# A change to a kernel

A Trainium2 kernel in Tile. Each change is traced through the code before it is run; then its result is given, and at the end why.

## The inputs

From the reference program:

~~~python
D_MODEL = 1024
BATCH = 1
SEQ = 1024
DEPTH = 2
PLE_DIM = 256
D_FF = 4 * D_MODEL
N_EVEN = (DEPTH + 1) // 2
N_ODD = DEPTH // 2
EPS = 1e-6
DIFF_DH = 64
DIFF_HEADS = D_MODEL // 256
DIFF_WIDTH = DIFF_HEADS * 2 * DIFF_DH
SWA_DH = 64
SWA_WIDTH = D_MODEL - DIFF_WIDTH
SWA_HEADS = SWA_WIDTH // SWA_DH
DILATED_CONFIGS = ((128, 1), (512, 4), (2048, 16))
Q_BLOCK = 128
SSM_GROUP_CH = 16
SSM_STATE = 64
SSM_WIDTH = D_MODEL // 2
SSM_GROUPS = SSM_WIDTH // SSM_GROUP_CH
CONV_WIDTH = D_MODEL - SSM_WIDTH
CONV_K = 3
EVEN_IN = 3 * DIFF_WIDTH + 3 * SWA_WIDTH
ODD_IN = SSM_WIDTH + 3 * CONV_WIDTH
kernel_name = 'hybrid_diffattn_dilated_s5_shortconv_trunk'
~~~

The reference program's inputs, by name, type and shape:

~~~text
x: float32 [1, 1024, 1024]
p: float32 [2, 1, 1024, 256]
norm_mix: float32 [2, 1024]
norm_mlp: float32 [2, 1024]
norm_ple: float32 [2, 1024]
w_mlp_in: float32 [2, 1024, 4096]
w_mlp_out: float32 [2, 4096, 1024]
w_ple_proj: float32 [2, 256, 1024]
w_ple_gate: float32 [2, 1024, 1024]
attn_w_in: float32 [1, 1024, 3072]
attn_w_out: float32 [1, 1024, 1024]
diff_lq1: float32 [1, 64]
diff_lk1: float32 [1, 64]
diff_lq2: float32 [1, 64]
diff_lk2: float32 [1, 64]
diff_sub_gain: float32 [1, 128]
rc_w_in: float32 [1, 1024, 2048]
rc_w_out: float32 [1, 1024, 1024]
ssm_lambda_re: float32 [1, 32, 64]
ssm_lambda_im: float32 [1, 32, 64]
ssm_log_dt: float32 [1, 32]
ssm_b_re: float32 [1, 32, 64, 16]
ssm_b_im: float32 [1, 32, 64, 16]
ssm_c_re: float32 [1, 32, 16, 64]
ssm_c_im: float32 [1, 32, 16, 64]
ssm_d: float32 [1, 32, 16]
ssm_w_glu: float32 [1, 512, 512]
conv_w: float32 [1, 3, 512]
norm_final: float32 [1024]
~~~

## The kernel

This version passes the check below. Parts that the changes do not touch are left out, as marked.

~~~python
# ... lines 1 to 6 stand in the diff
from contextlib import ExitStack
F32 = mybir.dt.float32
F32R = mybir.dt.float32r
BF16 = mybir.dt.bfloat16
I32 = mybir.dt.int32
AF = mybir.ActivationFunctionType
# ... lines 13 to 15 left out
LEFT, RIGHT = "left", "right"
P = 128
T = 1024
H = 512
D = 1024
KB = D // P
FB = 32
EPS = 1e-6
NEG = -1e30
class Weave:
    def __init__(self, fill, ratio):
        self.fill, self.ratio = fill, ratio
        self.lanes = {}
        self.now = self.main = self.filled = 0.0
    def add(self, lane, wait, f):
        self.lanes.setdefault(lane, []).append((self.now + wait, f))
    def fill_one(self):
        c = next(self.fill, None)
        if c is None:
            return False
        self.now += c
        self.filled += c
        return True
    def drain(self, until):
        while not until():
            heads = sorted((l[0][0], n) for n, l in self.lanes.items() if l)
            due = heads and heads[0][0] <= self.now
            if (not due or self.filled < self.main) and self.fill_one():
                continue
            lane = heads[0][1]
            _, f = self.lanes[lane].pop(0)
            t0 = self.now
            c = f()
            self.now = t0 + c
            self.main += c * self.ratio
    def finish(self):
        while self.fill_one():
            pass
class Trunk:
    def __init__(self, tc, A):
# ... lines 56 to 62 stand in the diff
        self.nc.vector.tensor_tensor(out, full, hi.bitcast(F32), ALU.subtract)
    def wtile(self, src, keep=None):
        raw = self.wp.tile([P, 1024], F32, tag="wr", bufs=2, name="wr")
        self.nc.sync.dma_start(raw, src)
        pool, n = (keep, KB - 3) if keep else (self.wp, 3)
        h = pool.tile([P, 1024], F32R, tag="wh", bufs=n, name="wh")
        l = pool.tile([P, 1024], F32R, tag="wl", bufs=n, name="wl")
        self.hi(h, raw)
        self.post(("a", 1024))
        self.weng.tensor_tensor(l, raw, h.bitcast(F32), ALU.subtract)
        return h, l
    def mm3(self, ps, L, R, first, last):
        mm = self.nc.tensor.matmul
        mm(ps, L[0], R[0], start=first, stop=False)
        mm(ps, L[0], R[1], start=False, stop=False)
        mm(ps, L[1], R[0], start=False, stop=last)
    def bank(self, w=H):
        pool = self.mp
        if self.mx is not None:
            pool = self.mp if self.bn % 8 < 2 else self.mx
            self.bn += 1
        t = pool.tile([P, 512], F32, tag="mm", name="mm")
        return t[:, :w]
    def stat_add(self, acc, h, first, pool):
        nc = self.nc
        if first:
            nc.scalar.activation(acc, h, AF.Square)
        else:
# ... lines 91 to 97 stand in the diff
        self.hi(ah, acc)
        self.lo(al, acc, ah)
        def sums(ps):
            nc.tensor.matmul(ps, self.ones, ah, start=True, stop=False)
            nc.tensor.matmul(ps, self.ones, al, start=False, stop=True)
        return self.rstd_of(sums, pool, width, tags2, bank or self.bank)
    def rstd_sum(self, accs, pool, width, tags, bank=None):
        def sums(ps):
            for a in accs:
                self.nc.tensor.matmul(ps, self.ones.bitcast(F32), a, start=a is accs[0], stop=a is accs[-1])
        return self.rstd_of(sums, pool, width, tags, bank or self.bank)
    def rstd_of(self, sums, pool, width, tags2, bank):
        nc = self.nc
        def fin(out, n_mean, eps, eng=nc.vector):
            ps = bank(width)
            sums(ps)
            v = pool.tile([P, width], F32, tag=tags2[0], bufs=tags2[2], name="rs_v")
            t = pool.tile([P, width], F32, tag=tags2[1], bufs=tags2[2], name="rs_t")
            nc.vector.tensor_scalar(v, ps, 1.0 / n_mean, eps, ALU.mult, ALU.add)
            nc.scalar.activation(t, v, AF.Ln)
            nc.scalar.activation(out, t, AF.Exp, scale=-0.5)
            eng.tensor_tensor(t, out, out, ALU.mult)
            if eng is nc.vector:
                eng.scalar_tensor_tensor(t, t, -0.5, v, ALU.mult, ALU.mult)
                eng.scalar_tensor_tensor(out, t, 1.5, out, ALU.add, ALU.mult)
            else:
                eng.tensor_tensor(t, t, v, ALU.mult)
                eng.tensor_scalar(t, t, -0.5, 1.5, ALU.mult, ALU.add)
# ... lines 126 to 132 stand in the diff
        self.hi(a, h, scale=g)
        self.nc.vector.scalar_tensor_tensor(b, h, g, a.bitcast(F32), ALU.mult, ALU.subtract)
        return a, b
    def gain(self, i, k):
        return self.gains[:, i * KB + k : i * KB + k + 1]
    def run(self):
        tc, nc, A = self.tc, self.nc, self.A
        pool = tc.tile_pool
        with pool(name="w", bufs=1, side=LEFT) as self.wp, \
# ... lines 142 to 150 left out
            xp = nxt.enter_context(pool(name="xs0", bufs=1, side=LEFT))
            for l in range(2):
                if l == 0:
                    self.attention(xp)
                with pool(name=f"md{l}", bufs=6, space=PSUM, reuse_waits="tile") as self.mx, ExitStack() as rs:
                    self.bn = 0
                    if l == 1:
                        self.recurrent(xp)
                    xq = rs.enter_context(pool(name=f"xq{l}", bufs=1, side=RIGHT, reuse_waits="tile"))
                    hs = ExitStack()
                    hp = hs.enter_context(pool(name=f"h{l}", bufs=1, side=RIGHT, reuse_waits="tile"))
                    self.ss = ExitStack()
                    sp = self.ss.enter_context(pool(name=f"st{l}", bufs=1, side=RIGHT, reuse_waits="tile"))
                    h, xs, st = self.out_proj(l, xp, hp, xq, sp)
                    nxt.close()
                    with pool(name=f"hid{l}", bufs=1, side=LEFT, reuse_waits="tile") as dp:
                        xs, st = self.mlp(l, h, xs, st, dp, hp, xq)
                    hs.close()
                    nxt = ExitStack()
                    xp = nxt.enter_context(pool(name=f"xs{l + 1}", bufs=1, side=LEFT, reuse_waits="tile"))
                    tp = rs.enter_context(pool(name=f"pl{l}", bufs=1, side=RIGHT, reuse_waits="tile"))
                    if l == 0:
                        self.ple(l, xs, st, tp, xp)
                    else:
                        self.ple_last(xs, st, tp, xp)
# ... lines 176 to 179 left out
    def consts(self):
        nc, A, cp = self.nc, self.A, self.cp
# ... lines 182 to 185 left out
        self.ones = cp.tile([P, P], F32R, name="ones")
        self.hi(self.ones, o)
        self.gains = cp.tile([P, 7 * KB], F32, name="gains")
        nc.sync.dma_start(self.gains, A["gains"])
    def dram(self):
        dp = self.dp
        self.y_d = [[dp.tile([P, T], F32, name=f"y{k}{s}") for s in "hl"] for k in range(KB)]
        self.pp_d = [[dp.tile([P, T], F32, name=f"pp{l}{m}") for m in range(KB)] for l in range(2)]
        self.s5_d = [[dp.tile([P, 512], F32, name=f"s5_{q}_{j}") for j in range(8)] for q in range(8)]
# ... lines 195 to 197 left out
    def chains(self, jobs, kbs):
        ps = [self.bank() for _ in jobs]
        for k in kbs:
            for (w, xs, col, n), b in zip(jobs, ps):
                s = slice(n * H, n * H + H)
                wk = col(k)
                self.mm3(b, (wk[0], wk[1]), (xs[k][0][:, s], xs[k][1][:, s]), k == kbs[0], k == kbs[-1])
# ... lines 205 to 208 left out
    def blocks(self, src, xs, count, kbs, out, lead=2, split=None, pre=()):
        m = 0
        while m < count:
            g = lead if m == 0 else 1
            ws = [pre[m + j] if m + j < len(pre) else self.wtile(src[m + j]) for j in range(g)]
            if m == 0 and split:
                jobs = [(w, self.cols(w), n, self.bank()) for w in ws for n in range(2)]
                for part in (kbs[:split], kbs[split:]):
                    for w, col, n, b in jobs:
                        s = slice(n * H, n * H + H)
                        for k in part:
                            self.mm3(b, col(k), (xs[k][0][:, s], xs[k][1][:, s]), k == kbs[0], k == kbs[-1])
                for j, (_, _, n, b) in enumerate(jobs):
                    out(j // 2, n, b)
                m += g
                continue
            jobs = [(w, xs, self.cols(w), n) for w in ws for n in range(2)]
# ... lines 226 to 228 left out
            else:
                for j, b in enumerate(self.chains(jobs, kbs)):
                    out(m + j // 2, j % 2, b)
            m += g
    def stats_new(self, acc, sq):
        return {"acc": None, "at": acc, "sq": sq}
    def stat_block(self, st, h):
        nc = self.nc
        if st["acc"] is None:
            st["acc"] = st["at"][0].tile([P, T], F32, tag=st["at"][1], bufs=st["at"][2], name="acc")
            nc.scalar.activation(st["acc"], h, AF.Square)
        else:
            sq = st["sq"][0].tile([P, T], F32, tag=st["sq"][1], bufs=st["sq"][2], name="sq")
            nc.scalar.activation(sq, h, AF.Square)
            nc.vector.tensor_tensor(st["acc"], st["acc"], sq, ALU.add)
    def rstd_full(self, st, rp, pool, n_z=4):
        r = rp.tile([P, T], F32, tag="rstd", bufs=1, name="rstd")
        hs = [slice(0, H), slice(H, T)]
# ... lines 247 to 255 left out
    def out_proj(self, l, xp, hp, xq, sp):
        nc, A = self.nc, self.A
# ... lines 258 to 268 left out
        h, xs, st = {}, [], self.stats_new((sp, "acc", 1), (sp, "sq", 1) if l == 0 else (xp, "rstd", 1))
# ... lines 270 to 281 left out
        nc, A = self.nc, self.A
# ... lines 283 to 328 left out
        nc, A = self.nc, self.A
        hn, nxs, st, ld, rs = {}, [], self.stats_new((xp, "rstd", 1), (tp, "sq", 1)), {}, []
# ... lines 331 to 352 left out
        self.st1, self.xs = st, nxs
    def ple_last(self, xs, st0, tp, wp):
        nc, A = self.nc, self.A
        ws, r, last, sq = {}, [], [], []
# ... lines 357 to 371 left out
        for t0, n in ((0, 512), (512, 256), (768, 256)):
            s = slice(t0, t0 + n)
            hn, acc = [], tp.tile([P, H], F32, tag="acc", bufs=2, name="acc")[:, :n]
            done, gate = {}, {}
# ... lines 376 to 386 left out
            def add(m):
# ... lines 388 to 392 left out
                else:
                    sq.append(tp.tile([P, H], F32, tag="sq", bufs=3, name="sq")[:, :n])
# ... lines 395 to 399 left out
            pps = []
            for m in range(KB):
                pps.append(tp.tile([P, H], F32, tag="pp", bufs=3, name="pp")[:, :n])
# ... lines 403 to 479 left out
        nc, A, tc = self.nc, self.A, self.tc
# ... lines 481 to 487 left out
                return pr.tile([P, G], dt, name="tiny", tag="tiny", bufs=13)
# ... lines 489 to 571 left out
    def s5_quad(self, q, pr, pw, rv, cr, ci, rot, sgn, nsgn):
        nc, A = self.nc, self.A
# ... lines 574 to 609 left out
        ct, st = big("ct"), big("st")
# ... lines 611 to 613 left out
        for j in range(7):
# ... lines 615 to 617 left out
            lo, hi = slice(0, n), slice(n, 2 * n)
# ... lines 619 to 627 left out
        def later():
# ... lines 629 to 632 left out
            kp = self.bank()
# ... lines 634 to 650 left out
        tc, nc, A = self.tc, self.nc, self.A
# ... lines 652 to 684 left out
    def rc_run(self):
        nc, A, ap = self.nc, self.A, self.ap
        v = nc.vector
        zt = lambda n="z": ap.tile([P, H], F32, name=n, tag="z", bufs=10)
        state = {}
        def load(q):
            state[q] = [ap.tile([P, 512], F32R if j < 6 else F32, name=f"s{j}", tag=f"s{j}", bufs=2) for j in range(8)]
# ... lines 692 to 694 left out
        self.rT = self.cp.tile([P, 8], F32, name="rT1")
        def rt():
            ps = self.bank(8)
            for t in range(8):
                nc.tensor.matmul(ps[:, t : t + 1], self.st1["acc"][:, t * P : t * P + P], self.ones[:, 0:1].bitcast(F32), start=True, stop=True)
# ... lines 700 to 707 left out
        def uproj(sb, outer=False):
# ... lines 709 to 711 left out
            def mm(ps, t, k):
# ... lines 713 to 738 left out
        def conv(cb):
# ... lines 740 to 765 left out
            for n in range(2):
                o = n * H
                acc = zt("cacc")
# ... lines 769 to 777 left out
        def fillers():
            yield from uproj(1)
            state["u1"] = True
            for cb in range(4):
                yield from conv(cb)
        load(0)
        for _ in uproj(0, True):
            pass
# ... lines 786 to 789 left out
        def quad(q):
            box = {}
            def f_t():
# ... lines 793 to 795 left out
                ps = self.bank()
# ... lines 797 to 800 left out
                self.hi(box["u"][0], ps)
                self.lo(box["u"][1], ps, box["u"][0])
                wv.add("s", 3.6, f_s)
                return 0.43
            def f_s():
                Mh, Ml, Gh, Gl, Ch, Cl, ct, st = state[q]
                uh, ul = box["u"]
                ps = self.bank()
                for g in range(4):
                    c = slice(g * P, g * P + P)
                    self.mm3(ps[:, c], (Gh[:, c], Gl[:, c]), (uh[:, c], ul[:, c]), True, True)
                S, t2 = zt("S"), zt("t2")
                tp, bt = slice(0, 64), slice(64, 128)
                v.tensor_tensor(S, ps, ct, ALU.mult)
                v.tensor_tensor(t2[tp], ps[bt], st[bt], ALU.mult)
                v.tensor_tensor(t2[bt], ps[tp], st[tp], ALU.mult)
                v.tensor_tensor(S, S, t2, ALU.add)
                X = zt("X")
                for g in range(4):
                    c = slice(g * P, g * P + P)
                    v.tensor_tensor_scan(X[:, c], self.dec[:, 4 * q + g : 4 * q + g + 1].to_broadcast([P, P]), S[:, c], 0.0, ALU.mult, ALU.add)
                t3, Y = zt("t3"), zt("Y")
                k3 = lambda a, r=slice(0, P): a[r].rearrange("p (g k) -> p g k", g=4)[:, :, 0:127]
                y3 = Y.rearrange("p (g k) -> p g k", g=4)
                v.memset(y3[:, :, 0:1], 0.0)
                v.tensor_tensor(k3(t3, tp), k3(X, bt), k3(st, bt), ALU.mult)
                v.tensor_tensor(k3(t3, bt), k3(X, tp), k3(st, tp), ALU.mult)
                v.tensor_tensor(k3(X), k3(X), k3(ct), ALU.mult)
                v.tensor_tensor(y3[:, :, 1:128], k3(X), k3(t3), ALU.subtract)
                box["x"] = [ap.tile([P, H], F32R, name="xc", tag=t, bufs=2) for t in ("xch", "xcl")]
                self.hi(box["x"][0], Y)
                self.lo(box["x"][1], Y, box["x"][0])
                wv.add("y", 14.5, f_y)
                return 1.27
            def f_y():
                Mh, Ml, Gh, Gl, Ch, Cl, ct, st = state.pop(q)
                uh, ul = box["u"]
                xh, xl = box["x"]
                ps = self.bank()
                for g in range(4):
                    c = slice(g * P, g * P + P)
                    self.mm3(ps[:, c], (uh[:, c], ul[:, c]), (Mh[:, c], Ml[:, c]), True, False)
                    self.mm3(ps[:, c], (xh[:, c], xl[:, c]), (Ch[:, c], Cl[:, c]), False, True)
                if q % 2 == 0:
                    state["Y"] = ap.tile([P, T], F32, name="Ya", tag="Ya", bufs=1)
                Ya = state["Y"]
                o = Ya.rearrange("p (t h g c) -> p h g t c", t=8, h=2, c=16)[:, q % 2]
                nc.scalar.copy(o, ps.rearrange("p (g t c) -> p g t c", g=4, c=16))
# ... lines 849 to 851 left out
            def f_g():
                Ya, b = state["Y"], q // 2
                for n in range(2):
                    ps = self.bank()
# ... lines 856 to 859 left out
                    nc.scalar.activation(a, ps, AF.Square)
                    v.tensor_scalar(a, a, 0.044715, 1.0, ALU.mult, ALU.add)
                    v.tensor_tensor(c, a, ps, ALU.mult)
                    nc.scalar.activation(c, c, AF.Sigmoid, scale=2.0 * math.sqrt(2.0 / math.pi))
                    v.tensor_tensor(c, c, ps, ALU.mult)
                    gh, gl = [ap.tile([P, H], F32R, name="gg", tag="z", bufs=10) for _ in range(2)]
                    self.hi(gh, c)
                    self.lo(gl, c, gh)
                    s = slice(n * H, n * H + H)
# ... lines 869 to 872 left out
        for q in range(8):
            if q == 4:
                while "u1" not in state:
# ... lines 876 to 878 left out
        wv.drain(lambda: not any(wv.lanes.values()))
        wv.finish()
    def attention(self, xp):
        tc, nc, A = self.tc, self.nc, self.A
# ... lines 883 to 928 stand in the diff
        yield 0.0
        for m in range(KB):
            if m == 2:
                w2 = self.wtile(A["w_pp"][2 * l + 1])
            ww = w if m < 4 else w2
            for n in range(2):
                s = slice(n * H, (n + 1) * H)
                b = self.bank()
                for k in range(2):
                    c = slice(k * 512 + (m % 4) * P, k * 512 + (m % 4) * P + P)
# ... lines 939 to 957 stand in the diff
        e = cp.tile([P, 2], F32, name="lexp")
        nc.scalar.activation(e, s, AF.Exp)
        self.nlam = cp.tile([P, 1], F32, name="nlam")
        lam_init = 0.8 - 0.6 * math.exp(-0.3 * 0)
        nc.vector.tensor_tensor(self.nlam, e[:, 1:2], e[:, 0:1], ALU.subtract)
# ... lines 963 to 966 left out
    def qk_out(self, i, which, n, ps):
        nc, ap = self.nc, self.ap
        d = self.qkt.setdefault(i, {})
        if which not in d:
            d[which] = [ap.tile([P, T], F32R, name=f"{which}{c}", tag=f"{which}{c}", bufs=2) for c in range(2)]
# ... lines 972 to 984 stand in the diff
            dst = d[which][c]
            nc.sync.dma_start(dst[me, t].bitcast(F32), h[me].bitcast(F32))
            nc.sync.dma_start(dst[ot, t].bitcast(F32), (h if which == "q" else l)[me].bitcast(F32))
    def qk(self, i):
        w1 = self.wtile(self.A["w_in0"][2 * i + 1])
        yield 0.0
        for which in "kq":
            w = w1
            for n in range(2):
                if n and which == "k":
                    w1 = self.wtile(self.A["w_in0"][2 * i])
                ps = self.bank()
                for k in range(KB):
                    c, s = slice(k * P, k * P + P), slice(n * H, n * H + H)
                    self.mm3(ps, (w[0][:, c], w[1][:, c]), (self.xs[k][0][:, s], self.xs[k][1][:, s]), k == 0, k == KB - 1)
                    if k < KB - 1:
# ... lines 1001 to 1016 stand in the diff
        yield 0.0
        nh = 2 if vc < 2 else 4
        for tb in range(8):
            ps = self.bank(256)
            for k in range(KB):
                c = slice((k % 4) * 256, (k % 4) * 256 + 256)
                s = slice(tb * P, tb * P + P)
                self.mm3(ps, (self.xs[k][0][:, s], self.xs[k][1][:, s]), (w[k // 4][0][:, c], w[k // 4][1][:, c]), k == 0, k == KB - 1)
                if k % 2 and k < KB - 1:
                    yield 0.65
# ... lines 1027 to 1053 stand in the diff
                next(gens[n])
        def step():
            while state["n"] < len(fill):
                n = state["n"]
                prime(n)
                if not may(fill[n]):
                    return None
                c = next(gens[n], None)
                if c is not None:
                    prime(n + 1)
                    return c
                done.add(fill[n])
                state["n"] += 1
            return None
        steps = [(i, qp) for i in range(8) for qp in range(4)]
        ratio = [1.3, 1.3, 1.3, 1.2, 1.1, 1.1, 1.1, 1.1]
# ... lines 1070 to 1076 stand in the diff
                at = max(at + 0.13, free[e]) + (0.1 + n / 1200 if e == "a" else 0.07 + n / 960)
                free[e] = at
            return at
        def urgent(at, *chain):
            for e, n in chain:
                c = 0.1 + n / 1200 if e == "a" else 0.07 + n / 960
                at = max(at + 0.13, min(free[e], at + 0.13 + HW)) + c
                free[e] = max(free[e] + c, at)
# ... lines 1085 to 1091 stand in the diff
            t["now"] += c
            t["fill"] += c
            return True
        def run_one(lane):
            due, i, f = lanes[lane].pop(0)
            t["now"] = max(t["now"], due())
            c = f()
            t["now"] += c
            t["main"] += c * ratio[i]
        def s_task(u):
            i, c, qb, st = u
            w = (qb + 1) * P
            def when():
                if t["maps"] == self.n_maps or ("qk", i) not in done:
                    return None
                return banks["S"][0 if w <= 512 else 1]
            def f():
                cost = self.emit_s(u, live)
                t["maps"] += 1
                at = t["now"]
                for n in range(0, w, 512):
                    k = min(512, w - n)
                    at += 2 * k / 2400
                    e = post(at, ("d", k))
                    take("S", e)
                e = post(e, ("a", w))
                if i < 4 and c:
                    self.combine(u, live)
                    t["maps"] -= 1
                    e = post(e, ("d", 1), ("d", 1), ("d", w))
                if c or i >= 4:
                    sdone[st, c, qb] = e + 0.13
                if qb == 7 and c:
                    state["s"] = i + 1
                return cost
            return when, i, f
        def t_tasks(st, c):
            i, qp = st
            box = {}
# ... lines 1131 to 1137 stand in the diff
                    if kp == 0:
                        box["maps"] = [live.pop((i, c or 0, qb)) for qb in (2 * qp, 2 * qp + 1)]
                    u = self.trans(box["maps"], qp, kp)
                    wd = 384 if kp == qp else 512
                    at = urgent(t["now"] + 0.43, ("a", wd), ("d", wd)) + 0.13
                    take("tp", at)
                    t["th"] += 1
                    lanes["pv"].append(((lambda: max(at, banks["o"][0] if kp == 0 else 0.0)), i, mk_pv(kp, u)))
                    if kp == qp:
# ... lines 1147 to 1149 left out
            def mk_pv(kp, u):
                def f():
                    if kp == 0:
                        box["o"] = self.o_half()
                    self.pvu(i, c or 0, qp, kp, u, box["o"])
                    t["th"] -= 1
                    cost = 0.64 if i < 4 else 0.43
                    if kp == qp:
# ... lines 1158 to 1169 stand in the diff
                        if qp == 3 and c != 0:
                            state["pv"] = i
                    return cost
                return f
            return [mk_t(kp) for kp in range(qp + 1)]
        def add_u(e, i, f):
            def u():
                nxt = f()
                at = t["now"] + 0.25
                if nxt:
                    at = post(at, *[("d", 2)] * 3, ("a", 2), ("a", 2), *[("d", 2)] * 4)
                    add_u(at, i, nxt)
                else:
                    at = post(at, ("d", 256))
                    post(at, ("a", 256), ("d", 256))
                take("S", at)
                return 0.25
            lanes["u"].append(((lambda: max(e + 0.13, banks["S"][0])), i, u))
        for st in steps:
            lanes["s"] += [s_task(u) for u in self.s_units(st)]
# ... lines 1190 to 1195 stand in the diff
            if (lane is None or t["fill"] < t["main"] - 2.0) and fill_step():
                continue
# ... lines 1198 to 1212 stand in the diff
        return [(i, c, qb, st) for qb in qbs for c in range(2)] if i < 4 else [(i, c, qb, st) for c in range(2) for qb in qbs]
    def emit_s(self, u, live):
        nc, ap = self.nc, self.ap
        i, c, qb, st = u
        if live.setdefault("tab", -1) < i // 4:
            live["tab"] = i // 4
            self.tab = ap.tile([P, T], F32, name="tab", tag="tab", bufs=1)
            nc.sync.dma_start(self.tab, self.A["tab"][i // 4])
        qk = self.qkt[i]
        w = (qb + 1) * P
        q = slice(qb * P, qb * P + P)
        me = slice(64 * c, 64 * c + 64)
        pt = ap.tile([P, T], F32, name="p", tag="p", bufs=self.n_maps)
        m = 3e38
        for n in range((w + 511) // 512):
            k = slice(n * 512, min(w, n * 512 + 512))
            S = self.sp.tile([P, 512], F32, name="S", tag="S")[:, : k.stop - k.start]
            nc.tensor.matmul(S, qk["q"][c][:, q], qk["k"][c][:, k], start=True, stop=False)
            nc.tensor.matmul(S, qk["ql"][me, q], qk["k"][c][me, k], start=False, stop=True)
            m2 = ap.tile([P, 1], F32, name="m", tag="m", bufs=6)
            nc.vector.tensor_tensor_reduce(pt[:, k], S, self.tab[:, T - w + k.start : T - w + k.stop], -0.125, m, ALU.add, ALU.min, m2)
            m = m2
        if c == 0 and qb % 2 == 0:
            live[st, "den"] = ap.tile([P, 4], F32, name="den", tag="den", bufs=6)
        den = live[st, "den"][:, 2 * (qb % 2) + c : 2 * (qb % 2) + c + 1]
        nc.scalar.activation(pt[:, :w], pt[:, :w], AF.Exp, bias=m, scale=-1.0, accum_out=den)
        live[i, c, qb] = pt
        return max(0.21, w * 0.00084)
    def combine(self, u, live):
        nc = self.nc
        i, c, qb, st = u
        w = (qb + 1) * P
        d0, d1 = [live[st, "den"][:, 2 * (qb % 2) + j : 2 * (qb % 2) + j + 1] for j in range(2)]
        p0, p1 = live[i, 0, qb], live.pop((i, 1, qb))
# ... lines 1247 to 1250 left out
    def trans(self, maps, qp, kp):
        nc, ap = self.nc, self.ap
        tps = self.tp.tile([P, 512], F32, name="tp", tag="tp", bufs=2)
        spans = []
        for kb in (2 * kp, 2 * kp + 1):
            off = (kb % 2) * 256
            js = (0, 1) if 2 * qp >= kb else (1,)
            for n, j in enumerate(js):
# ... lines 1259 to 1266 stand in the diff
        return th, tl, spans
    def pvu(self, i, c, qp, kp, unit, o):
        nc = self.nc
        th, tl, spans = unit
        for kb, off, n in spans:
            q = slice(off, off + n)
            oq = o[:, 256 - n : 256]
            first, fin = kb == 0, kb == 2 * qp + 1
            v = self.vt[i // 2, kb]
            if i < 4:
                h0 = (i % 2) * 256
                self.mm3(oq, (v[:, h0 : h0 + 128], v[:, h0 + 128 : h0 + 256]), (th[:, q], tl[:, q]), first, fin)
            else:
                h0 = ((i % 2) * 2 + c) * 128
                vv = v[:, h0 : h0 + 128]
                nc.tensor.matmul(oq, vv, th[:, q], start=first, stop=False)
                nc.tensor.matmul(oq, vv, tl[:, q], start=False, stop=fin)
    def out_a(self, st, o, live):
        nc, ap = self.nc, self.ap
# ... lines 1286 to 1295 stand in the diff
                nc.tensor.matmul(ps[:, j : j + 1], sq[:, j * P : j * P + P], self.ones[:, 0:1].bitcast(F32), start=True, stop=True)
            rd, x, y, f = tiny("rd"), tiny("vx"), tiny("vy"), tiny("vf")
            v.reciprocal(rd, den)
            v.tensor_tensor(x, ps[:, 0:2], rd, ALU.mult)
            v.tensor_tensor(x, x, rd, ALU.mult)
            v.tensor_scalar(x, x, 1.0 / P, 1e-5, ALU.mult, ALU.add)
            nc.scalar.activation(y, x, AF.Ln)
            nc.scalar.activation(f, y, AF.Exp, scale=-0.5)
            v.tensor_tensor(y, f, f, ALU.mult)
            v.scalar_tensor_tensor(y, y, -0.5, x, ALU.mult, ALU.mult)
            v.scalar_tensor_tensor(f, y, 1.5, f, ALU.add, ALU.mult)
# ... lines 1307 to 1313 stand in the diff
        return sums
    def out_b(self, st, c, o, live):
# ... lines 1316 to 1332 stand in the diff
            v.tensor_tensor(y, y, ps, ALU.mult)
            self.y_out(st, y)
        return scale
    def spread(self, fs):
        ps = self.sp.tile([P, 512], F32, name="S", tag="S")[:, :256]
        for j, f in enumerate(fs):
            self.nc.tensor.matmul(ps[:, j * P : j * P + P], f, self.ident, start=True, stop=True)
        return ps
    def y_out(self, st, y):
# ... lines 1342 to 1345 left out
        self.hi(yh, y)
        self.lo(yl, y, yh)
        s = slice(qp * 256, qp * 256 + 256)
# ... lines 1349 to 1353 left out
def host(I):
# ... lines 1355 to 1357 left out
    A = {}
    A["xT"] = c(f("x")[0].T).reshape(KB, P, T)
# ... lines 1360 to 1363 left out
    qk = []
    for i in range(8):
        q0 = (0 if i < 4 else 1536) + (i % 4) * P
        qk += [w[:, q0 : q0 + P], w[:, q0 + 512 : q0 + 512 + P]]
    A["w_in0"] = c(np.stack([mtiles(b)[0] for b in qk]))
    v = []
    for vc in range(4):
        v0 = (1024 if vc < 2 else 2560) + (vc % 2) * 256
        v.append(w[:, v0 : v0 + 256].reshape(2, 4, P, 256).transpose(0, 2, 1, 3).reshape(2, P, 1024))
# ... lines 1373 to 1376 left out
    tb = np.where((d >= 0) & (cnt > 0), 8.0 * np.log(np.maximum(cnt, 1)), NEG)
    A["tab"] = np.stack([ta, tb]).astype(np.float32)
# ... lines 1379 to 1384 left out
    gb, gc, xt = [mtiles(w[:, 512 + j * 512 : 1024 + j * 512]) for j in range(3)]
    A["w_c"] = c(np.stack([x[j] for j in range(4) for x in (gc, xt, gb)]))
# ... lines 1387 to 1395 left out
    A["sgn"] = np.concatenate([-np.ones((64, 1)), np.ones((64, 1))]).astype(np.float32)
# ... lines 1397 to 1400 left out
    A["lqk"] = c(np.broadcast_to(l, (P, 256)))
    A["sub_gain"] = c(f("diff_sub_gain")[0].reshape(P, 1))
    return A
def kernel(**inputs):
# ... lines 1405 to 1409 left out
    A = {n: nc.dram_tensor(n, a.shape, mybir.dt.from_np(a.dtype), kind="ExternalInput").ap() for n, a in arrays.items()}
# ... lines 1411 to 1414 left out
    y = got.reshape(D, 8, P).transpose(2, 1, 0).reshape(1, T, D)
    return np.ascontiguousarray(y)
~~~

## The check

Each version is built for the chip and then run in the instruction-level simulator with its race detector on. The run must end, and the outputs must be finite and agree with the reference within bounds. A version can fail by a data race, a semaphore race, a deadlock, NaN or inf, wrong values, a read of memory that it has not written, or a refusal by the build. The simulator fills memory that was never written with NaN and refuses most reads of bytes that still belong to an earlier tile. Tile gives a tile its slot at its first write; tiles of one tag take their slots in the order in which the code first writes them, while other ready work may be reordered; a deadlock over slots is found when the kernel is built. The race detector takes semaphore waits and drains, with what follows from them, as order. Queue order serves between TensorE's matmuls and transposes, except in the row-tile case below; on another engine it does not order a compute instruction's write after an earlier compute instruction's read, whatever the distance. It also counts as data races, when nothing orders them, two engines on one PSUM bank and 32-partition quadrant, reads included; two matmuls from different row tiles of one tiling mode into one bank and quadrant; and two Pool instructions in which different Q7 cores both read or both write the same 16 partitions, the cores being counted from each operand's start partition. A wait on an engine's compute instruction covers its earlier compute instructions. Most reads of SBUF or PSUM bytes last written under another tensor's name are refused, padding included.

## Change 1, to the kernel above

~~~diff
--- before.py
+++ after.py
@@ -1,6 +1,6 @@
 import math
-PRIO=('pv','u','t','s');HW=0.6;NM=7
-EPSW=0.0
+PRIO=('t','pv','s','u');HW=0.6;NM=6;TH=2;PP0=1;YB=1
+EPSW=-0.3
 import concourse.bass as bass
 import concourse.tile as tile
 from concourse import mybir
@@ -56,7 +56,8 @@
         self.tc, self.nc, self.A = tc, tc.nc, A
         self.mx = None
         self.n_maps = NM
-        self.post = lambda *chain: None
+        self.post = self.chained = lambda *chain: None
+        self.new = False
     def hi(self, out, in_, scale=1.0):
         self.nc.scalar.activation(out, in_, AF.Copy, scale=scale)
     def lo(self, out, full, hi):
@@ -91,7 +92,7 @@
             sq = pool.tile([P, acc.shape[1]], F32, tag="p", bufs=self.n_maps, name="sq")
             nc.scalar.activation(sq, h, AF.Square)
             nc.vector.tensor_tensor(acc, acc, sq, ALU.add)
-    def rstd_split(self, acc, pool, width, tags, tags2=("z", "z", 3), bank=None):
+    def rstd_split(self, acc, pool, width, tags, tags2=("z", "z", 4), bank=None):
         nc = self.nc
         ah = pool.tile([P, width], F32R, tag=tags[0], bufs=tags[2], name="rs_a")
         al = pool.tile([P, width], F32R, tag=tags[1], bufs=tags[2], name="rs_b")
@@ -126,7 +127,7 @@
                 eng.tensor_tensor(out, t, out, ALU.mult)
         return fin
     def rstd(self, out, acc, pool, width, n_mean, eps):
-        self.rstd_split(acc, pool, width, ("th", "tl", 2))(out, n_mean, eps)
+        self.rstd_split(acc, pool, width, ("th", "tl", TH))(out, n_mean, eps)
     def xsplit(self, h, g, xp):
         a = xp.tile([P, T], F32R, tag="xh", bufs=KB, name="xh")
         b = xp.tile([P, T], F32R, tag="xl", bufs=KB, name="xl")
@@ -883,46 +884,77 @@
         with tc.tile_pool(name="at", bufs=1, side=RIGHT) as self.ap, \
              tc.tile_pool(name="sps", bufs=3, space=PSUM) as self.sp, \
              tc.tile_pool(name="tps", bufs=1, space=PSUM) as self.tp:
-            self.at_start(xp)
+            self.o2, self.on = None, 0
+            v0 = self.at_start(xp)
             self.weng = nc.gpsimd
-            self.at_run()
+            self.at_run(v0)
             self.weng = nc.vector
     def at_start(self, xp):
         nc, A, ap = self.nc, self.A, self.ap
-        pps = self.ple_proj(0, ["p"] * 4)
-        for _ in range(12):
-            next(pps)
-        hs = [slice(0, H), slice(H, T)]
-        xt = [ap.tile([P, T], F32, name="x", tag=("q0", "q1", "k0", "k1")[k % 4], bufs=2) for k in range(KB)]
-        acc = [ap.tile([P, H], F32, name="acc", tag="p", bufs=self.n_maps) for s in hs]
-        for n, s in enumerate(hs):
-            for k in range(KB):
-                nc.sync.dma_start(xt[k][:, s], A["xT"][k][:, s])
-                self.stat_add(acc[n], xt[k][:, s], k == 0, ap)
-        self.w0 = {x: self.wtile(self.A["w_in0"][x == "k"]) for x in "qk"}
-        r = ap.tile([P, T], F32, name="rstd", tag="p", bufs=self.n_maps)
+        v = nc.vector
+        w = {}
         self.xs = [[xp.tile([P, T], F32R, tag=t, bufs=KB, name=t) for t in ("xh", "xl")] for k in range(KB)]
-        for n, s in enumerate(hs):
-            for _ in range(10):
-                next(pps, None)
-            self.rstd(r[:, s], acc[n], ap, H, D, EPS)
-            for k in range(KB):
-                x = xt[k][:, s]
-                nc.vector.scalar_tensor_tensor(x, x, self.gain(0, k), r[:, s], ALU.mult, ALU.mult)
-                self.hi(self.xs[k][0][:, s], x)
-                self.lo(self.xs[k][1][:, s], x, self.xs[k][0][:, s])
-        for _ in pps:
-            pass
+        ps = {(x, n): (self.sp.tile([P, 512], F32, name="S", tag="S") if x == "k" else self.tp.tile([P, 512], F32, name="tp", tag="tp", bufs=2))
+              for x in "kq" for n in range(2)}
+        acc = [ap.tile([P, T], F32, name="acc", tag="p", bufs=self.n_maps) for _ in range(2)]
+        sq = [None, None]
+        for k in range(KB):
+            x = ap.tile([P, T], F32, name="x", tag=("q0", "q1", "k0", "k1")[k % 4], bufs=2)
+            if k == 0:
+                w["k"] = self.wtile(A["w_in0"][1])
+            nc.sync.dma_start(x, A["xT"][k])
+            if k == 0:
+                w["q"] = self.wtile(A["w_in0"][0])
+            self.hi(self.xs[k][0], x, scale=self.gain(0, k))
+            v.scalar_tensor_tensor(self.xs[k][1], x, self.gain(0, k), self.xs[k][0].bitcast(F32), ALU.mult, ALU.subtract)
+            if k < 2:
+                nc.scalar.activation(acc[k], x, AF.Square)
+            else:
+                sq = ap.tile([P, T], F32, name="sq", tag="p", bufs=self.n_maps)
+                nc.scalar.activation(sq, x, AF.Square)
+                (nc.gpsimd if k % 2 else v).tensor_tensor(acc[k % 2], acc[k % 2], sq, ALU.add)
+            c = slice(k * P, k * P + P)
+            for y in "kq":
+                for n in range(2):
+                    s = slice(n * H, n * H + H)
+                    self.mm3(ps[y, n], (w[y][0][:, c], w[y][1][:, c]), (self.xs[k][0][:, s], self.xs[k][1][:, s]), k == 0, k == KB - 1)
         self.lam()
-    def ple_proj(self, l, tags):
+        self.r0 = ap.tile([P, T], F32, name="rstd", tag="rstd", bufs=1)
+        self.rT0 = ap.tile([P, 8], F32, name="rT", tag="rT", bufs=1)
+        self.qkt, self.vt = {}, {}
+        v0 = self.vproj(0)
+        next(v0)
+        for _ in range(8):
+            next(v0)
+        self.rstd_tokens(self.rT0, acc, ap, lambda w: self.sp.tile([P, 512], F32, name="S", tag="S")[:, :w])
+        for n in range(2):
+            s = slice(n * H, n * H + H)
+            self.rstd_sum([a[:, s] for a in acc], ap, H, ("z", "z", 4), lambda w: self.o_half(H))(self.r0[:, s], D, EPS)
+            for y in "kq":
+                self.qk_out(0, y, n, ps[y, n])
+        return v0
+    def rstd_tokens(self, out, accs, pool, bank):
+        nc = self.nc
+        v = nc.vector
+        ps = bank(8)
+        for t in range(8):
+            for a in accs:
+                nc.tensor.matmul(ps[:, t : t + 1], a[:, t * P : t * P + P], self.ones[:, 0:1].bitcast(F32), start=a is accs[0], stop=a is accs[-1])
+        x, y = [pool.tile([P, 8], F32, name="rt", tag="rt", bufs=2) for j in range(2)]
+        v.tensor_scalar(x, ps, 1.0 / D, EPS, ALU.mult, ALU.add)
+        nc.scalar.activation(y, x, AF.Ln)
+        nc.scalar.activation(out, y, AF.Exp, scale=-0.5)
+        v.tensor_tensor(y, out, out, ALU.mult)
+        v.scalar_tensor_tensor(y, y, -0.5, x, ALU.mult, ALU.mult)
+        v.scalar_tensor_tensor(out, y, 1.5, out, ALU.add, ALU.mult)
+    def ple_proj(self, l):
         nc, A, ap = self.nc, self.A, self.ap
         ps = []
         w = self.wtile(A["w_pp"][2 * l])
         for k in range(2):
             raw = self.wp.tile([P, T], F32, tag="wr", bufs=2, name="praw")
             nc.sync.dma_start(raw, A["pT"][l, k])
-            h = ap.tile([P, T], F32R, tag=tags[2 * k], bufs=self.n_maps if tags[0] == "p" else 2, name="ph")
-            lo = ap.tile([P, T], F32R, tag=tags[2 * k + 1], bufs=self.n_maps if tags[0] == "p" else 2, name="pl")
+            h, lo = [ap.tile([P, T], F32R, tag=t + str(k), bufs=2, name="ph") for t in "qk"]
             self.hi(h, raw)
             self.lo(lo, raw, h)
             ps.append((h, lo))
@@ -939,19 +971,20 @@
                     self.mm3(b, (ww[0][:, c], ww[1][:, c]), (ps[k][0][:, s], ps[k][1][:, s]), k == 0, k == 1)
                     if k == 0:
                         yield 0.65
-                t = ap.tile([P, H], F32, name="ppo", tag="z", bufs=3)
+                t = ap.tile([P, H], F32, name="ppo", tag="z", bufs=4)
                 if n:
                     nc.vector.tensor_copy(t, b)
                 else:
                     nc.scalar.copy(t, b)
+                self.chained(("d" if n else "a", H))
                 nc.sync.dma_start(self.pp_d[l][m][:, s], t)
                 yield 0.65
     def lam(self):
         nc, A, cp = self.nc, self.A, self.cp
-        l = self.ap.tile([P, 4 * 64], F32, name="lqk", tag="z", bufs=3)
+        l = self.ap.tile([P, 4 * 64], F32, name="lqk", tag="z", bufs=4)
         nc.sync.dma_start(l, A["lqk"])
         s = cp.tile([P, 2], F32, name="lsum")
-        j = self.ap.tile([P, 64], F32, name="ljunk", tag="z", bufs=3)
+        j = self.ap.tile([P, 64], F32, name="ljunk", tag="z", bufs=4)
         for c in range(2):
             nc.vector.tensor_tensor_reduce(j, l[:, c * 128 : c * 128 + 64], l[:, c * 128 + 64 : c * 128 + 128], 1.0, 0.0,
                                            ALU.mult, ALU.add, s[:, c : c + 1])
@@ -972,13 +1005,16 @@
             if which == "q":
                 d["ql"] = ap.tile([P, T], F32R, name="ql", tag="ql", bufs=2)
         t = slice(n * H, (n + 1) * H)
-        h = ap.tile([P, H], F32R, name="zh", tag="z", bufs=3)
-        self.hi(h, ps)
+        z = ap.tile([P, H], F32, name="z", tag="z", bufs=4)
+        nc.vector.tensor_tensor(z, ps, self.r0[:, t], ALU.mult)
+        h = ap.tile([P, H], F32R, name="zh", tag="z", bufs=4)
+        self.hi(h, z)
         if which == "q":
             l = d["ql"][:, t]
         else:
-            l = ap.tile([P, H], F32R, name="zl", tag="z", bufs=3)
-        self.lo(l, ps, h)
+            l = ap.tile([P, H], F32R, name="zl", tag="z", bufs=4)
+        self.lo(l, z, h)
+        self.chained(("d", H))
         self.post(("a", H), ("d", H))
         for c in range(2):
             me, ot = slice(64 * c, 64 * c + 64), slice(64 - 64 * c, 128 - 64 * c)
@@ -1001,16 +1037,6 @@
                         yield 0.65
                 self.qk_out(i, which, n, ps)
                 yield 0.65
-    def qk_first(self):
-        w = self.w0
-        for n in range(2):
-            ps = [self.bank() for _ in "qk"]
-            for k in range(KB):
-                for x, b in zip("qk", ps):
-                    c, s = slice(k * P, k * P + P), slice(n * H, n * H + H)
-                    self.mm3(b, (w[x][0][:, c], w[x][1][:, c]), (self.xs[k][0][:, s], self.xs[k][1][:, s]), k == 0, k == KB - 1)
-            for x, b in zip("qk", ps):
-                self.qk_out(0, x, n, b)
     def vproj(self, vc):
         nc, ap = self.nc, self.ap
         w = [self.wtile(self.A["w_v0"][2 * vc + j]) for j in range(2)]
@@ -1027,27 +1053,25 @@
             v = ap.tile([P, 512], F32R, name="v", tag="v", bufs=8)
             v4 = v.rearrange("p (h s d) -> p h s d", h=nh, s=2)
             p3 = ps.rearrange("p (h d) -> p h d", h=nh)
-            self.hi(v4[:, :, 0, :], p3)
-            self.lo(v4[:, :, 1, :], p3, v4[:, :, 0, :])
-            self.post(("a", 256), ("d", 256))
+            rt = self.rT0[:, tb : tb + 1]
+            self.hi(v4[:, :, 0, :], p3, scale=rt)
+            nc.vector.scalar_tensor_tensor(v4[:, :, 1, :], p3, rt, v4[:, :, 0, :].bitcast(F32), ALU.mult, ALU.subtract)
+            self.chained(("a", 256), ("d", 256))
             self.vt[vc, tb] = v
             yield 0.65
-    def at_run(self):
+    def at_run(self, v0):
         ap, nc = self.ap, self.nc
-        self.qkt, self.vt = {}, {}
-        self.o2, self.on = None, 0
-        self.qk_first()
         fill = [("v", 0)]
         for i in range(1, 8):
-            fill += [("qk", i)] + ([("v", i // 2)] if i % 2 == 0 else [])
+            fill += [("qk", i)] + ([("v", i // 2)] if i % 2 == 0 else []) + ([("pp", 0)] if i == PP0 else [])
         fill += [("pp", 1)]
-        made = {"qk": self.qk, "v": self.vproj, "pp": lambda l: self.ple_proj(l, ["q0", "q1", "k0", "k1"])}
-        gens, done = {}, {("qk", 0)}
+        made = {"qk": self.qk, "v": self.vproj, "pp": self.ple_proj}
+        gens, done = {0: v0}, {("qk", 0)}
         state = {"n": 0, "s": 0, "pv": -1}
         def may(f):
             if f[0] == "v":
                 return state["pv"] >= 2 * f[1] - 1
-            return state["s"] >= (f[1] - 1 if f[0] == "qk" else 7)
+            return state["s"] >= (f[1] - 1 if f[0] == "qk" else 7 if f[1] else PP0)
         def prime(n):
             if n < len(fill) and n not in gens and (fill[n][0] != "pp" or may(fill[n])):
                 gens[n] = made[fill[n][0]](fill[n][1])
@@ -1070,7 +1094,7 @@
         lanes = {x: [] for x in ("pv", "u", "t", "s")}
         t = {"now": 0.0, "main": 0.0, "fill": 0.0, "maps": 0, "th": 0, "o": 0.0}
         free = {"a": 0.0, "d": 0.0}
-        banks = {"S": [0.0] * 3, "tp": [0.0] * 2, "o": [0.0] * 2}
+        banks = {"S": [0.0] * 3, "tp": [0.0] * 2, "o": [0.0], "mm": [0.0] * 2}
         live, sdone = {}, {}
         def post(at, *chain):
             for e, n in chain:
@@ -1085,7 +1109,15 @@
             return at
         def take(ring, end):
             banks[ring] = banks[ring][1:] + [end]
-        def fill_step():
+        def chained(*chain):
+            take("mm", post(t["now"] + 0.65, *chain))
+            self.new = True
+        def fill_due():
+            return banks["mm"][0] if self.new else 0.0
+        def fill_step(force=False):
+            if not force and fill_due() > t["now"]:
+                return False
+            self.new = False
             c = step()
             if c is None:
                 return False
@@ -1131,7 +1163,7 @@
             def mk_t(kp):
                 def when():
                     e = sdone.get((st, 1 if c is None else c, 2 * qp + 1))
-                    if e is None or (i // 2, 2 * kp + 1) not in self.vt or t["th"] == 2:
+                    if e is None or (i // 2, 2 * kp + 1) not in self.vt or t["th"] == TH:
                         return None
                     return max(banks["tp"][0], e if kp == 0 else 0.0)
                 def f():
@@ -1158,12 +1190,12 @@
                         at = t["now"] + cost
                         if i < 4:
                             sq = self.out_a(st, box["o"], live)
-                            e = post(at, ("a", 256), ("a", 256))
+                            e = urgent(at, ("a", 256), ("a", 256))
                             take("o", e)
                             add_u(e, i, sq)
                         else:
                             bc = self.out_b(st, c, box["o"], live)
-                            e = post(at, ("a", 256), ("d", 256))
+                            e = urgent(at, ("a", 256), ("d", 256))
                             take("o", e)
                             if c:
                                 add_u(e, i, bc)
@@ -1190,6 +1222,7 @@
             for c in (None,) if st[0] < 4 else (0, 1):
                 lanes["t"] += t_tasks(st, c)
         self.post = lambda *chain: post(t["now"], *chain)
+        self.chained = chained
         while any(lanes.values()):
             due = {x: lanes[x][0][0]() if lanes[x] else None for x in lanes}
             lane = next((x for x in PRIO if due[x] is not None and due[x] <= t["now"] + EPSW), None)
@@ -1198,15 +1231,17 @@
             if lane is None:
                 due = {x: lanes[x][0][0]() if lanes[x] else None for x in lanes}
                 lane = min((x for x in lanes if due[x] is not None), key=lambda x: due[x])
+                if fill_due() < due[lane] and fill_step(True):
+                    continue
             run_one(lane)
-        self.post = lambda *chain: None
+        self.post = self.chained = lambda *chain: None
         while step() is not None:
             pass
-    def o_half(self):
+    def o_half(self, w=256):
         if self.o2 is None:
             self.o2 = self.tp.tile([P, 512], F32, name="o", tag="o", bufs=1)
         self.on ^= 1
-        return self.o2[:, self.on * 256 : self.on * 256 + 256]
+        return self.o2[:, :w] if w > 256 else self.o2[:, self.on * 256 : self.on * 256 + 256]
     def s_units(self, st):
         i, qp = st
         qbs = (2 * qp, 2 * qp + 1)
@@ -1259,8 +1294,8 @@
                 nc.tensor.transpose(tps[:, off + n * P : off + n * P + P], maps[j][:, kb * P : kb * P + P], self.ident)
             spans.append((kb, off, len(js) * P))
         wd = 384 if kp == qp else 512
-        th = ap.tile([P, 512], F32R, name="th", tag="th", bufs=2)
-        tl = ap.tile([P, 512], F32R, name="tl", tag="tl", bufs=2)
+        th = ap.tile([P, 512], F32R, name="th", tag="th", bufs=TH)
+        tl = ap.tile([P, 512], F32R, name="tl", tag="tl", bufs=TH)
         with self.tc.high_priority():
             self.hi(th[:, :wd], tps[:, :wd])
             self.lo(tl[:, :wd], tps[:, :wd], th[:, :wd])
@@ -1286,10 +1321,11 @@
         v = nc.vector
         den = live.pop((st, "den")).rearrange("p (q c) -> p q c", c=2)[:, :, 0]
         ob = ap.tile([P, 256], F32, name="ob", tag="ob", bufs=2)
-        nc.scalar.copy(ob, o)
-        sq = ap.tile([P, 256], F32, name="sq2", tag="z", bufs=3)
-        nc.scalar.activation(sq, o, AF.Square)
-        tiny = lambda n: ap.tile([P, 2], F32, name=n, tag="tiny", bufs=8)
+        sq = ap.tile([P, 256], F32, name="sq2", tag="z", bufs=4)
+        with self.tc.high_priority():
+            nc.scalar.copy(ob, o)
+            nc.scalar.activation(sq, o, AF.Square)
+        tiny = lambda n: ap.tile([P, 2], F32, name=n, tag="tiny", bufs=6)
         def sums():
             ps = self.sp.tile([P, 512], F32, name="S", tag="S")
             for j in range(2):
@@ -1307,7 +1343,7 @@
             v.tensor_tensor(f, f, rd, ALU.mult)
             def scale():
                 ps = self.spread([f[:, j : j + 1].to_broadcast([P, P]) for j in range(2)])
-                y = ap.tile([P, 256], F32, name="y", tag="y", bufs=2)
+                y = ap.tile([P, 256], F32, name="y", tag="y", bufs=YB)
                 v.scalar_tensor_tensor(y, ob, self.sg, ps, ALU.mult, ALU.mult)
                 self.y_out(st, y)
             return scale
@@ -1316,17 +1352,18 @@
         nc, ap = self.nc, self.ap
         v = nc.vector
         if c == 0:
-            live[st, "y"] = ap.tile([P, 256], F32, name="y", tag="y", bufs=2)
+            live[st, "y"] = ap.tile([P, 256], F32, name="y", tag="y", bufs=YB)
         y = live[st, "y"]
-        t = ap.tile([64, 256], F32, name="of", tag="ob", bufs=2)
-        nc.scalar.copy(t, o[64:128])
-        v.tensor_tensor(y[64 * c : 64 * c + 64], o[0:64], t, ALU.add)
+        with self.tc.high_priority():
+            t = ap.tile([64, 256], F32, name="of", tag="ob", bufs=2)
+            nc.scalar.copy(t, o[64:128])
+            v.tensor_tensor(y[64 * c : 64 * c + 64], o[0:64], t, ALU.add)
         if c == 0:
             return None
         den = live.pop((st, "den"))
         live.pop((st, "y"))
         v.reciprocal(den, den)
-        d = ap.tile([P, 256], F32, name="rden", tag="rden", bufs=1)
+        d = ap.tile([P, 256], F32, name="rden", tag="ob", bufs=2)
         nc.scalar.copy(d.rearrange("p (q d) -> p q d", d=64), den.unsqueeze(2).to_broadcast([P, 4, 64]))
         def scale():
             ps = self.spread([d[:, j * P : j * P + P] for j in range(2)])
~~~

### Trace

1. Hunks in order, what each touches.
   - Constants: `PRIO` reordered, `NM=6`, `TH=2`, `PP0=1`, `YB=1`, `EPSW=-0.3`.
   - `Trunk.__init__`: `self.chained` and `self.new`.
   - `rstd_split`: default tags to ("z","z",4). `rstd`: th/tl at `TH`.
   - `attention`: `o2`/`on` set early; `v0` passed from `at_start` to `at_run`.
   - `at_start`: rewritten. The gain alone is split into `self.xs`, q and k of pair 0 run inside the load loop into two S and two tp banks, and 1/rms is applied later from `r0` (row form) and `rT0` (token form).
   - `rstd_tokens`: new, writes its `out` [P, 8]. `ple_proj`: tags q0/q1/k0/k1, z at 4.
   - `lam`, `qk_out`: z at 4, `qk_out` multiplies by `self.r0`. `qk_first` removed.
   - `vproj`: scales by `rt = self.rT0[:, tb : tb + 1]`.
   - `at_run`: takes `v0`, schedules ("pp", 0), new fill timing with an "mm" ring. `o_half`: whole bank when w > 256.
   - `trans`, `out_a`, `out_b`: buffer counts, high priority, `rden` moved to tag ob.

2. PSUM in `at_start`. The dict comprehension puts k at two S tiles (sp has 3), q at two tp tiles (bufs=2). `rstd_tokens` takes the third S tile. `rstd_sum` uses `o_half(H)`, which returns `self.o2[:, :w]` with w=512: the whole o bank. `vproj` calls `self.bank(256)`, and `self.mx` is None, so that is the mm ring in `self.mp`. No two live tiles want one slot: S holds k0, k1 and the token sums, and o is free at the start.

3. Load loop. For k=0, x takes tag q0; k=4 takes q0 again, second of two buffers; k=7 is the second k1. `self.hi(..., scale=self.gain(0, k))` is a per-partition [P,1] scale on ScalarE, which the Trainium skill's ScalarE page allows as a pointer operand. At k=0 and 1, `acc[k]` is first written by `Square`; at k=2..7, `sq` is written and then added, VectorE for even k and Pool for odd k. Pool's operands are all SBUF. The p tag holds two acc and up to four sq of 6. Each accumulator has a writer before its reader.

4. Accumulation flags: `k == 0` starts and `k == KB - 1` stops each of four groups, each in its own bank, so no `first_mm` clears another group's bits. This holds for the middle trip k=4 too, which runs three matmuls with neither flag per bank.

5. Now the new names `r0` and `rT0`. Both are only declared at first:
   `self.rT0 = ap.tile([P, 8], F32, name="rT", tag="rT", bufs=1)`.
   Writer of `r0`: the function returned by `rstd_sum`, called before `self.qk_out(0, y, n, ps[y, n])` for the same n. The slice `r0[:, t]` read there is the one just written, so `r0` is in order.
   Writer of `rT0`: only `rstd_tokens(self.rT0, ...)`, whose first write to it is `nc.scalar.activation(out, y, AF.Exp, scale=-0.5)`. Is any reader traced earlier?

6. The code before that call is
   `v0 = self.vproj(0)`, `next(v0)`, `for _ in range(8): next(v0)`.
   The first `next` loads two weight tiles and stops at `yield 0.0`. In each tb, the k loop yields at `if k % 2 and k < KB - 1`: k=1, 3, 5, that is three yields; k=7 does not yield. The fourth yield is the closing one after `self.vt[vc, tb] = v`.
   - next 1, 2, 3: tb=0 at k=1, 3, 5.
   - next 4: tb=0, k=6 and 7, then `rt = self.rT0[:, 0:1]`, `self.hi(v4[:, :, 0, :], p3, scale=rt)`, and the VectorE `scalar_tensor_tensor(..., p3, rt, ...)`; closing yield.
   - next 5, 6, 7: tb=1 at k=1, 3, 5.
   - next 8: tb=1 finishes, reading `rT0[:, 1:2]` twice.
   So four instructions that read `rT0` are traced before `rstd_tokens` is called.

7. Could Tile put the later write in front? Dependencies are recorded as instructions are traced, from the tile's access history. At the traced reads no write exists, so no read-after-write edge can be made; the later Exp becomes a write after those reads. The tile also gets its slot at its first write, so at the reads it has none. The reads therefore see bytes that were never written under this name. Only three or fewer nexts would stop short of the first `rt`; eight do not.

8. Could `rT0` have an earlier writer? `ap` is opened in `attention`, the tag "rT" appears in the printed code only here, and `rT1` in `rc_run` is another tile in `cp`. Nothing memsets it. The fault stays.

9. Remaining places, briefly. `qk_out` takes z, zh and zl from a 4-buffer ring, three live at once for "k": fits. `gens = {0: v0}` continues v at tb=2, after `rT0` exists. `self.vt` and `self.qkt` are set before `v0` runs. In `made`, `ple_proj(l)` matches its new signature. `rden` in ob replaces one 1 KiB tile; t's last read precedes d in `out_b` for c=1.

10. `YB=1`: in `out_b` the tile y lives from c=0 until `scale` in lane u, and u is last in `PRIO`. Could the next step's c=0 write be emitted before the old y is read? Possibly. Then the new first write waits for the old y's release while the old `scale` is later in code; other ready work may be reordered, so this is a risk and not a proven deadlock. The deciding lanes depend on cost numbers not worked out here. The SBUF total cannot be formed, since many tiles are left out; maps fall by one 4 KiB tile while `r0` adds 4 KiB and z one 2 KiB buffer.

11. Weighing: the read of `rT0` in steps 6 and 7 happens on every schedule, at the first two v blocks, before anything else could turn wrong. If it were let through, NaN would follow in `vt[0, 0]`, but the access itself comes first. The `YB` cycle is only possible. The forecast is a failure by a read of never-written memory.

Verdict before the run: it reads memory that it has not written, or goes out of bounds (chance of passing: 4 in 100).

### Result

The version read memory that it had not written, or went out of bounds.

~~~text
RuntimeError: Attempt to read data for sbuf tensor rT_406 (id: 55) accessed memory that's uninitialized
~~~

## Trying a fix

Steps 5 to 7 already found it. The message's `rT_406` is `self.rT0`, named "rT"; id 55 is that tensor's own number. The swap below supplies the write before all four early reads and keeps the eight early `next(v0)` calls, which cutting them to three would not.

~~~diff
--- before.py
+++ after.py
@@ -925,7 +925,7 @@
         v0 = self.vproj(0)
         next(v0)
+        self.rstd_tokens(self.rT0, acc, ap, lambda w: self.sp.tile([P, 512], F32, name="S", tag="S")[:, :w])
         for _ in range(8):
             next(v0)
-        self.rstd_tokens(self.rT0, acc, ap, lambda w: self.sp.tile([P, 512], F32, name="S", tag="S")[:, :w])
         for n in range(2):
             s = slice(n * H, n * H + H)
~~~

Every read of `rT0` now follows `rstd_tokens`, so each gets a read-after-write dependency. The token sums need `acc`, `self.ones` and the third S tile, and the two `rt` tiles have two buffers, so no slot cycle arises; tile counts and the state handed to `at_run` are unchanged. The failing version reached the simulator, so it had passed the build, which speaks against a `YB=1` deadlock. A fault behind the first bad read, or in left-out lines, remains possible. Chance of passing: 87 in 100.

The patched version passed the check.

The run confirms that `rT0` is now written before any V block reads it; the patched version was not run on a chip. The patch cures the fault by program order and switches off no check. It gives up the early place of the first two V blocks' matmuls, which are now traced after the token sums rather than before them. No other printed line shows the same slip.

## Why change 1 failed

The deciding rule is the check's: most reads of memory that was never written are refused, and this one was, as the message shows. The code supplies the order, since a write traced after a read cannot be that read's source. Before the change, `vproj` needed no such order: it split the product with `self.hi(v4[:, :, 0, :], p3)`, and 1/rms was already in `self.xs`.

A chip would be harmed too, by the code: the first two blocks of V would be scaled by whatever bytes lay there. That is not run.

The trace in hindsight. The forecast of the failure was right. Step 6 decided it: one yield at the start, then four per block, so the eight calls finish exactly blocks 0 and 1 with four `rT0` reads. Step 5 gives the only printed writer, and step 7 the missing edge. On step 7's remark that the tile has no slot at the reads: the failing version was built, and the message names the tensor whose bytes were read. The missing edge does not need that remark. Step 8 speaks only for printed code. Step 10's `YB=1` is unchanged in the patched version, which was built and passed, so the doubt about a cycle is settled for this build, as is the SBUF total it left open. Step 11's "before anything else could turn wrong" is too strong: a deadlock over slots would be found when the kernel is built, before any read is simulated.

To carry over. Outside a `tile_critical` body, a read that needs a tile's data must be traced after the instruction that first writes the bytes it reads. Where a generator is stepped ahead by a fixed number of `next` calls, count its yields to see which reads are traced before the call that writes the tile.
